# A change to a kernel

A Trainium2 kernel in raw Bass. Each change is traced through the code before it is run; then its result is given, and at the end why.

## The inputs

From the reference program:

~~~python
D_MODEL = 1024
BATCH = 1
SEQ = 1024
DEPTH = 1
DEC_BATCH = 8
DEC_SEQ = 4
PAST_LEN = 8192
PAGE_SIZE = 128
S5_WIDTH = D_MODEL // 4
S5_GROUP = 16
S5_GROUPS = S5_WIDTH // S5_GROUP
S5_STATE = 64
S5_DT_MIN = 1e-3
S5_DT_MAX = 1e-1
RW_WIDTH = D_MODEL // 2
RW_HEAD = 64
RW_HEADS = RW_WIDTH // RW_HEAD
RW_DECAY_LORA = 32
RW_AAA_LORA = 32
RW_GATE_LORA = 64
RW_COLS = 3 * RW_WIDTH + RW_DECAY_LORA + RW_AAA_LORA + RW_GATE_LORA
RW_SPLITS = (RW_WIDTH, 2 * RW_WIDTH, 3 * RW_WIDTH, 3 * RW_WIDTH + RW_DECAY_LORA,
             3 * RW_WIDTH + RW_DECAY_LORA + RW_AAA_LORA)
RW_GN_EPS = 1e-5 * RW_HEAD
HG_WIDTH = D_MODEL // 4
HG_HEAD = 64
HG_HEADS = HG_WIDTH // HG_HEAD
HG_CHUNK = 16
HG_GATE_FLOOR = 1e-30
N_BRANCH = 3
IN_COLS = S5_WIDTH + RW_COLS + 4 * HG_WIDTH + N_BRANCH * D_MODEL
D_FF = 256 * ((8 * D_MODEL // 3 + 255) // 256)
CONV_W = 3
RMS_EPS = 1e-6
F32 = jnp.float32
kernel_name = 'hybrid_s5_rwkv7_hgrn2_convffn_step'
~~~

The reference program's inputs, by name, type and shape:

~~~text
x_prompt: float32 [1, 1024, 1024]
x_sample: float32 [8, 4, 1024]
c_prompt: float32 [1, 1024]
c_sample: float32 [8, 1024]
state_s5: float32 [1, 8, 16, 64, 2]
state_rwkv_shift: float32 [1, 8, 1664]
state_rwkv: float32 [1, 8, 8, 64, 64]
state_hgrn: float32 [1, 8, 4, 64, 64]
state_ffn_conv: float32 [1, 8, 2, 5632]
w_ada: float32 [1, 1024, 6144]
b_ada: float32 [1, 6144]
g_mix: float32 [1, 1024]
g_ffn: float32 [1, 1024]
w_in: float32 [1, 1024, 6016]
s5_lambda_re: float32 [1, 16, 64]
s5_lambda_im: float32 [1, 16, 64]
s5_log_dt: float32 [1, 16]
s5_b_re: float32 [1, 16, 64, 16]
s5_b_im: float32 [1, 16, 64, 16]
s5_c_re: float32 [1, 16, 16, 64]
s5_c_im: float32 [1, 16, 16, 64]
s5_d: float32 [1, 256]
s5_w_glu: float32 [1, 256, 256]
s5_b_glu: float32 [1, 256]
rw_mu: float32 [1, 1664]
rw_w0: float32 [1, 512]
rw_w2: float32 [1, 32, 512]
rw_a0: float32 [1, 512]
rw_a2: float32 [1, 32, 512]
rw_g2: float32 [1, 64, 512]
rw_k_k: float32 [1, 512]
rw_k_a: float32 [1, 512]
rw_r_k: float32 [1, 8, 64]
rw_ln_w: float32 [1, 512]
rw_ln_b: float32 [1, 512]
hg_lb: float32 [1, 256]
hg_norm: float32 [1, 256]
w_lift_a: float32 [1, 256, 1024]
w_lift_b: float32 [1, 512, 1024]
w_lift_c: float32 [1, 256, 1024]
w_out: float32 [1, 1024, 1024]
w_up: float32 [1, 1024, 5632]
conv_w: float32 [1, 3, 5632]
conv_b: float32 [1, 5632]
w_down: float32 [1, 2816, 1024]
final_g: float32 [1024]
~~~

## The kernel

This version passes the check below. Parts that the changes do not touch are left out, as marked.

~~~python
import math
from contextlib import ExitStack
import concourse.bass as bass
from concourse import mybir
F32 = mybir.dt.float32
BF16 = mybir.dt.bfloat16
ALU = mybir.AluOpType
ACT = mybir.ActivationFunctionType
MUL, ADD, SUB, MAX = ALU.mult, ALU.add, ALU.subtract, ALU.max
P = 128
D = 1024
KT = D // P
TP = 1024
NS, LS = 8, 4
TS = NS * LS
T = TP + TS
DS = 4
MP = TP // DS
M = T // DS
G, GW = 3, T // 3
NSEQ = 1 + NS
SW = 256
NJ = 8
RC = 1664
RT = RC // P
HW = 256
FF = 2816
FT = FF // P
RCH = 64
NC = TP // RCH
DC = slice(TP, T)
RN = TP // RCH + 1
STEPS = TP // RCH + 1
LEVELS = 6
C_DECAY = math.exp(-0.5)
TWO_PI_HI = 6.28125
TWO_PI_LO = 2 * math.pi - 6.28125
ROUND = 12582912.0
PI_SAFE = 3.1415925
RMS_EPS = 1e-6
GN_EPS = 1e-5 * 64
RING_OUT = 10 * G + 8 + 4 * G + 13 * G
RING_UP = RING_OUT + 8 * G
N_SMALL = 24
HK0 = 4
HALVES = ((0, 12), (12, 22))
ROWS = (
# ... lines 48 to 53 left out
def gate_tiles(c):
    return (2 * c, 2) if c < 4 else (4 + c, 1) if c < 8 else (12 + 3 * (c - 8), 3)
def fill_parts(q):
    return [(m // KT, m % KT) for m in range(2 * KT * q // 10, 2 * KT * (q + 1) // 10)]
# ... lines 58 to 71 left out
def trunk(nc, I, O):
    ctx = ExitStack()
    def sb(name, shape, dt=F32):
        return ctx.enter_context(nc.sbuf_tensor(name, shape, dt))
    with ctx:
        XQ = 9
        hT = sb("hT", [P, KT, T])
        Y = sb("Y", [P, KT, T])
        W = sb("W", [P, 2, 4096])
        PAR = sb("PAR", [P, 3, P])
        MOD = sb("MOD", [P, 48, NSEQ])
        GSC = sb("GSC", [P, 2, KT, NSEQ])
# ... lines 84 to 102 left out
        AR = 24220
        arena = sb("arena", [P, AR])
        def carve(off, *shape):
            n = math.prod(shape)
            assert off + n <= AR, (off, shape)
            a = arena[:, off:off + n]
            if len(shape) == 1:
                return a
            names = "abcd"[:len(shape)]
            return a.rearrange(f"p ({' '.join(names)}) -> p {' '.join(names)}", **dict(zip(names, shape)))
        ps = ctx.enter_context(nc.psum_tensor("ps", [P, 8, 512], F32))
        pb = [ps[:, i, :] for i in range(8)]
        sems = {}
        def sem(name):
            if name not in sems:
                sems[name] = ctx.enter_context(nc.semaphore(name))
            return sems[name]
        def par(name, j=0, n=1, lo=0, hi=P):
            for t, rows in enumerate(ROWS):
                at = 0
                for nm, k in rows:
                    if nm == name:
                        return PAR[lo:hi, t, at + j:at + j + n]
                    at += k
            raise KeyError(name)
# ... lines 128 to 139 left out
        FIR = carve(0, NJ, DS, 32)
        wglu = carve(1024, 2, SW)
        ZH = carve(2112, 4, 2, T)
        fine, coarse = ZH[:, 2, 0, 0:1024], ZH[:, 2, 1, 0:64]
        U4 = carve(11328, NJ, M)
        SS = carve(13440, 2, NJ, M + 1)
        BB = carve(13440, 2, NJ, DS, 32)
        C0 = carve(15488, 2, NJ, 32)
        BRI = carve(16000, 2, NJ, 16)
        CRI = carve(16256, 2, 2, 2, 64)
        BBt = carve(16768, 2, NJ, 16)
        CB = carve(17024, 2, NJ, 16)
        CT = carve(17280, 2, NJ, 16)
# ... lines 153 to 157 left out
        GY = carve(21840, 2, NJ, DS, 32)
# ... lines 159 to 162 left out
        KS = carve(10560, T)
        E1, E2, E3, E4, E5, E6 = (carve(11616 + o, n) for o, n in ((0, 528), (528, 264), (792, 128), (920, 64),
                                                                   (984, 32), (1016, 16)))
        att = carve(12672, T)
        Vtok, Ktok = carve(13728, NC + 1, RCH), carve(14816, NC + 1, RCH)
        HK = carve(14816, T)
        Vseq = carve(15904, NS, RCH)
        Sc = carve(16416, NC, RCH)
        Sd = carve(17440, 2, NS, RCH)
        Sdo = carve(18464, NS, RCH)
        Hn = carve(18976, T)
        Z = [carve(1065 * i, 1065) for i in range(4)]
        ARp = carve(4260, RN, 2, RCH)
# ... lines 176 to 180 left out
        LA = carve(17700, 8, 2, RCH)
        KA = carve(18724, 8, 2, RCH)
# ... lines 183 to 188 left out
        PC = carve(22628, 16 + NS)
# ... lines 190 to 195 left out
        SR = C1[:, 0:512].rearrange("p (a b) -> p a b", a=8)
        SO = C1[:, 0:576].rearrange("p (a b) -> p a b", a=9)
        MG = carve(10496, KT, T)
# ... lines 199 to 202 left out
        UL = 2 + TP + 6 * NS
# ... lines 204 to 217 left out
        def wsrc(kind, c):
# ... lines 219 to 233 left out
            if kind == "lift":
                cs = slice(512 * c, 512 * (c + 1))
                return [(0, 2, 512, I["w_lift_a"][0][:, cs]), (1024, 4, 512, I["w_lift_b"][0][:, cs]),
                        (3072, 2, 512, I["w_lift_c"][0][:, cs])]
            if kind == "out":
                return [(0, 8, 512, I["w_out"][0][:, c * 512:(c + 1) * 512])]
# ... lines 240 to 249 left out
        def wslot(i, off, n, cols):
            return W[:, i % 2, off:off + n * cols].rearrange("p (k c) -> p k c", k=n)
        def gcol(g):
            return slice(g * GW, (g + 1) * GW)
        def xrows(i):
            return P if i < 8 else TS
        def xsrc(i):
            return I["x_prompt"][0][P * i:P * (i + 1), :] if i < 8 else I["x_sample"].rearrange("n t d -> (n t) d")
        def xrow(i):
            return Y[0:P, i, 0:D] if i < 8 else xr[0:TS, 0, :]
        gst = Z[0][:, 0:T].rearrange("p (b t) -> p b t", b=3)
        gates = nc.dram_tensor("gates", [24, P, T], F32, kind="Internal").ap()
        fine = fine.rearrange("p (r j t) -> p r j t", r=2, j=NJ)
        coarse = coarse.rearrange("p (r j t) -> p r j t", r=2, j=NJ)
        ctab, stab, mtab = (Y[:, 2:8, :].rearrange("p a b -> p (a b)")[:, NJ * M * i:NJ * M * (i + 1)] for i in range(3))
        res_t = sb("res_t", [P, TS])
        ldt = sb("ldt", [NJ, 2])
        pflag = sb("pflag", [P, 1])
        LT = [C1[:, 512 * i:512 * i + 512].rearrange("p (c t) -> p c t", c=8) for i in range(2)]
        flag = sb("flag", [P, 1])
        def lt_count(j, bt, l):
            return 10 * j + 5 * bt + l
        def hg_group(n):
            return (n // 6, n % 6) if n < 24 else (n // 3 - 4, n % 3)
        def tk_count(j, bt):
            return 8 * j + 4 * bt
        def half_of(h):
            return slice(64 * h, 64 * h + 64)
        def low_half(h):
            return slice(64 * h, 64 * h + TS)
        def side(c, h):
            return half_of(h)
        def wide(b):
            return ps[:, b:b + 3, :].rearrange("p b t -> p (b t)")
        block = ctx.enter_context(nc.Block())
        @block.sync
        def _(sp):
            n_small = [0]
            def small(dst, src):
                n_small[0] += 1
                sp.dma_start(dst, src).then_inc(sem("small_in"), 16)
            def vec(a):
                while len(a.shape) > 1:
                    a = a[0] if a.shape[0] == 1 else a.rearrange("a b -> (a b)")
                return a.rearrange("(r c) -> r c", c=P)
            sp.dma_start(crow[0:1, :], I["c_prompt"]).then_inc(sem("c_in"), 16)
            sp.dma_start(crow[1:NSEQ, :], I["c_sample"]).then_inc(sem("c_in"), 16)
            def weights(i):
                k, c, _ = chunks[i]
                if i >= 2:
                    sp.wait_ge(sem("gemm_done"), signals[i - 1])
                for off, n, cols, src in wsrc(k, c):
                    sp.dma_start(wslot(i, off, n, cols), src.rearrange("(k p) c -> p k c", p=P))\
                        .then_inc(sem(f"w_in{i % 2}"), 16)
            for i in range(4):
                sp.dma_start(xrow(i), xsrc(i)).then_inc(sem("x_in0"), 16)
# ... lines 306 to 322 left out
            def load_x(i):
                sp.dma_start(xr[0:xrows(i), i % 2, :], xsrc(i)).then_inc(sem(f"x_in{i % 2}"), 16)
# ... lines 325 to 339 left out
            for t in range(2):
                for h in range(2):
                    sp.dma_start(Sd[half_of(h), t],
                                 I["state_hgrn"][0][:, 2 * t + h].rearrange("n k v -> k n v")).then_inc(sem("hs_in"), 16)
            for i in range(index[("ada", 4)], index[("rkv", 0)] + 1):
# ... lines 345 to 384 left out
        def _(pool):
            done = [0]
            def step(ins):
                done[0] += 1
                ins.then_inc(sem("pool_step"), 1)
                pool.wait_ge(sem("pool_step"), done[0])
# ... lines 391 to 395 left out
            for q in range(4):
                qp = slice(32 * q, 32 * q + 32)
                step(pool.affine_select(out=sel[qp, :], in_=sel[qp, :], compare_op=ALU.not_equal, fill=1.0, base=0,
                                        pattern=[[-1, NSEQ]], channel_multiplier=1))
            pool.memset(ones[:], 1.0).then_inc(sem("consts_ready"), 1)
# ... lines 401 to 406 left out
            for h in range(2):
                hp = slice(64 * h, 64 * h + 64)
                step(pool.affine_select(out=idS[hp], in_=idS[hp], compare_op=ALU.not_equal, fill=1.0, base=0,
                                        pattern=[[-1, RCH]], channel_multiplier=1))
# ... lines 411 to 421 left out
                for l in range(LEVELS):
                    B = 1 << l
# ... lines 424 to 452 left out
            for h in range(2):
                ct, st = prompt(j4(ctab, h)), prompt(j4(stab, h))
                A = [coarse[:, r, 4 * h:4 * h + 4, :].unsqueeze(3).to_broadcast([P, 4, 4, 64]) for r in range(2)]
                B = [fine[:, r, 4 * h:4 * h + 4, :].unsqueeze(2).to_broadcast([P, 4, 4, 64]) for r in range(2)]
# ... lines 457 to 469 left out
            def out(name, dst, src):
                stored[name] = stored.get(name, 0) + 16
                pool.dma_start(dst, src).then_inc(sem(name), 16)
# ... lines 473 to 515 left out
        def _(pe):
            readers = {}
            last_read = {}
            def take(*banks):
                for b in banks:
                    if b in last_read:
                        pe.wait_ge(sem(last_read[b][0]), last_read[b][1])
            def give(name, *banks):
                readers[name] = readers.get(name, 0) + 1
                for b in banks:
                    last_read[b] = (name, readers[name])
            def mm(out, lhsT, rhs, start=True, stop=True):
                return nc.tensor.matmul(out, lhsT, rhs, start=start, stop=stop, skip_group_check=True)
            def turn(out, in_):
                n = in_.shape[0]
                return nc.tensor.transpose(out, in_, ident[0:n, 0:n])
            ring = [0]
            def gemm(w, c0, nk, rhs, reader):
                for g in range(G):
                    b = ring[0] % 6
                    ring[0] += 1
                    take(b)
                    for k in range(nk):
                        m = mm(pb[b][:, 0:GW], w[:, k, c0:c0 + P], rhs(k)[:, gcol(g)], k == 0, k == nk - 1)
                    m.then_inc(sem("gemm_done"), 1)
                    give(reader, b)
            def arrived(i):
                pe.wait_ge(sem(f"w_in{i % 2}"), loads[i])
            def gates_part(c, n, k0, k1, b=None):
                b = 6 + n % 2 if b is None else b
                if k0 == 0:
                    arrived(index[("gate", c)])
                    take(b)
                w8 = wslot(index[("gate", c)], 0, 8, P * gate_tiles(c)[1])
                for k in range(k0, k1):
                    m = mm(pb[b][:, 0:GW], w8[:, k, P * (n // G):P * (n // G + 1)], hT[:, k, gcol(n % G)],
                           k == 0, k == KT - 1)
                if k1 == KT:
                    m.then_inc(sem("gemm_done"), 1)
                    give("gate_ev", b)
# ... lines 556 to 583 left out
            def ada_rows(c, b):
                i = index[("ada", c)]
                arrived(i)
                w = wslot(i, 0, 8, 512)
                take(b)
                for h in range(2):
                    for q in range(4):
                        m = mm(pb[b][32 * q:32 * q + 32, :], cs32[:, 4 * h + q, :], w[:, 4 * h + q, :], h == 0, h == 1)
                m.then_inc(sem("gemm_done"), 1)
                give("ada_ev", b)
            def ada_cols(c, b):
                pe.wait_ge(sem("ada_ev"), c + 1)
                rows_, at = (adaT, 4 * c) if c < 4 else (adaT2, 0)
                if c >= 4:
                    take(b)
                for q in range(4):
                    t = at + q
                    m = mm(pb[b][:, NSEQ * t:NSEQ * (t + 1)], rows_[:, c % 2, P * q:P * (q + 1)], sel[:, :])
                m.then_inc(sem("ada_done"), 1)
                if c >= 4:
                    give("mod_rest", b)
# ... lines 605 to 621 left out
            def norm(n):
                pe.wait_ge(sem("acc_ready"), n)
                take(0, 1, 2)
                for g in range(G):
                    m = mm(pb[g][:, 0:GW], ones[:], (None, sq2, sq3)[n][:, 1, gcol(g)])
                m.then_inc(sem("sq_done"), 1)
                give("rstd_ready", 0, 1, 2)
# ... lines 629 to 659 left out
            take(7)
            def rep4(b, cols, lhsT, rhs, start=True, stop=True):
                for p_ in range(DS):
                    m = mm(pb[b][32 * p_:32 * p_ + 32, cols], lhsT, rhs, start, stop)
                return m
            for q in range(4):
                m = rep4(7, slice(2 * q, 2 * q + 2), ident[:, 32 * q:32 * q + 32], par("s5_d", 0, 2))
            m.then_inc(sem("ct_turned"), 1)
            give("ct_ev", 7)
            misc = [0]
            def misc_bank():
                misc[0] += 1
                take(6 + misc[0] % 2)
                return 6 + misc[0] % 2
            def hg_tiles(c, *tiles):
                i = index[("hg", c)]
                arrived(i)
                for q in tiles:
                    gemm(wslot(i, 0, 8, 512), P * q, 8, h, "z_ev")
            hg_tiles(0, 0, 1, 2, 3)
            pe.wait_ge(sem("s5_set"), 3)
            for a in range(2):
# ... lines 682 to 684 left out
                for j in range(4 * a, 4 * a + 4):
                    o = P * (j % 4)
                    for ri in range(2):
                        rep4(b, slice(o, o + 32), BB[:, ri, j, 0, :], C0[:, ri, j, :], ri == 0, ri == 1)
                    for ri in range(2):
                        m = rep4(b, slice(o + 32, o + P), BB[:, ri, j, 0, :],
                                 GY[:, ri, j, 0:3, :].rearrange("p l c -> p (l c)"), ri == 0, ri == 1)
                m.then_inc(sem("ct_turned"), 1)
# ... lines 693 to 700 left out
            def y5(half):
                pe.wait_ge(sem("ct_ev"), 4)
                pe.wait_ge(sem("s5_scanned"), half + 1)
                for j in range(4 * half, 4 * half + 4):
                    b = misc_bank()
                    for ri in range(2):
                        mm(pb[b][:, 0:M], GY[:, ri, j, :, :].rearrange("p l c -> p (l c)"), SS[:, ri, j, 0:M],
                           ri == 0, False)
                    mm(pb[b][:, 0:M], FIR[:, j, :, :].rearrange("p o c -> p (o c)"), U4[:, j, :], False, True)\
                        .then_inc(sem("y5_done"), 1)
                    give("y5_ev", b)
            hg_tiles(1, 0, 1)
            y5(0)
            hg_tiles(1, 2)
            y5(1)
            for q in range(4):
                b = misc_bank()
                for r in range(4):
                    m = turn(pb[b][0:NSEQ, P * r:P * (r + 1)], ls5[:, q // 2, 4 * (q % 2) + r, :])
                m.then_inc(sem("s5_lturned"), 1)
                give("s5_rows", b)
            hg_tiles(1, 3)
            def to_tokens(src, b):
                take(b, b + 1, b + 2)
                for c in range(NC):
                    for hh in range(2):
                        mm(wide(b)[side(c, hh), RCH * c:RCH * (c + 1)], src[half_of(hh), RCH * c:RCH * (c + 1)],
                           idS[half_of(hh), :])
                for hh in range(2):
                    m = mm(wide(b)[low_half(hh), TP:TP + RCH], src[half_of(hh), DC], idS[half_of(hh), :])
                m.then_inc(sem("tok_done"), 1)
                give("tok_ev", b, b + 1, b + 2)
            def values_turned(t):
                pe.wait_ge(sem("z_ev"), 8 * G)
                to_tokens(ZH[:, 2, t, :], 0)
            def keys_turned(t):
                pe.wait_ge(sem("lv_ready"), 8 * t + 8)
                to_tokens(KS, 0)
            def level(t, l):
                b = 0 if l % 2 == 0 else 3
                pe.wait_ge(sem("lv_ready"), 8 * t + l + 2)
                take(b, b + 1, b + 2)
                qp = ZH[:, 0, t, :]
                for c in range(NC):
                    cs = slice(RCH * c, RCH * (c + 1))
                    for hh in range(2):
                        m = mm(wide(b)[side(c, hh), cs], KS[half_of(hh), cs], qp[half_of(hh), cs])
                if l < 2:
                    for hh in range(2):
                        m = mm(wide(b)[low_half(hh), DC], KS[half_of(hh), DC], qp[half_of(hh), DC])
                m.then_inc(sem("lv_done"), 1)
                give("lv_ev", b, b + 1, b + 2)
            def updates(t):
                pe.wait_ge(sem("tok_ev"), 2 * t + 2)
                pe.wait_ge(sem("vseq_ready"), t + 1)
                take(3, 4, 5)
                for c in range(NC):
                    for hh in range(2):
                        mm(wide(3)[half_of(hh), RCH * c:RCH * (c + 1)], Ktok[side(c, hh), c, :], Vtok[side(c, hh), c, :])
                for hh in range(2):
                    m = mm(pb[5][half_of(hh), :], Ktok[low_half(hh), NC, :],
                           Vseq[low_half(hh), :, :].rearrange("p n v -> p (n v)"))
                m.then_inc(sem("u_done"), 1)
                give("u_ev", 3, 4, 5)
            def outputs(t):
                pe.wait_ge(sem("lv_ev"), 7 * t + 7)
                pe.wait_ge(sem("hg_states"), t + 1)
                take(0, 1, 2)
                qp = ZH[:, 0, t, :]
                for c in range(NC):
                    cs = slice(RCH * c, RCH * (c + 1))
                    for hh in range(2):
                        hp = half_of(hh)
                        mm(wide(0)[hp, cs], Vtok[side(c, hh), c, :], att[side(c, hh), cs], True, c == 0)
                        if c:
                            mm(wide(0)[hp, cs], Sc[hp, c - 1, :], qp[hp, cs], False, True)
                for hh in range(2):
                    hp = half_of(hh)
                    mm(pb[2][hp, 0:TS], Vtok[low_half(hh), NC, :], att[low_half(hh), DC], True, False)
                    for n in range(NS):
                        ds = slice(LS * n, LS * (n + 1))
                        m = mm(pb[2][hp, ds], Sd[hp, t, n, :], qp[hp, TP:T][:, ds], False, n == NS - 1)
                m.then_inc(sem("o_done"), 1)
                give("o_ev", 0, 1, 2)
            def head_sums(t):
                pe.wait_ge(sem("hsq_ready"), t + 1)
                take(3, 4, 5)
                for g in range(G):
                    m = mm(pb[3 + g][:, 0:GW], hones[:], HK[:, gcol(g)])
                m.then_inc(sem("hn_done"), 1)
                give("hn_ev", 3, 4, 5)
            def gate(*ns):
                for n in ns:
                    gates_part(*hg_group(n), 0, KT)
            values_turned(0)
            pe.wait_ge(sem("s5_in"), 16 * 7)
            pe.wait_ge(sem("y5_ev"), NJ)
            for m_ in range(2):
                for g in range(G):
                    b = misc_bank()
# ... lines 801 to 835 left out
            def heads(fn):
                for hh in range(2):
                    m = fn(slice(64 * hh, 64 * hh + 64))
                return m
            for j in range(4):
# ... lines 841 to 916 left out
                        def half_mm(b, lhsT, rhs, half):
                            for c in range(4 * half, 4 * half + 4):
                                m = heads(lambda hp: mm(pb[b][hp, 64 * (c % 4):64 * (c % 4) + 64],
                                                        lhsT[hp, c, :], rhs[hp, c, :]))
                            return m
# ... lines 922 to 957 left out
                    def ahead(c):
                        bu, bd = (4, 6)[c % 2], (5, 1)[c % 2]
                        take(bu, bd)
                        heads(lambda hp: mm(pb[bu][hp, 0:64], XT[hp, c, :], X[hp, c, :], True, False))
                        heads(lambda hp: mm(pb[bd][hp, 0:64], Kt_[hp, c, :], Vt[hp, c, :], True, False))
# ... lines 963 to 975 left out
                        def y_state(hp):
                            o = pb[7][hp, 64 * c:64 * c + 64]
                            mm(o, S0[hp, :], ARp[hp, ci, 1, :], True, False)
                            return mm(o, Vt[hp, c, :], KA[hp, c, 1, :], False, False)
# ... lines 980 to 1015 left out
                def dg(hp):
                    mm(pb[0][hp, 0:64], GTs[hp, 0, :], idS[hp, :], True, False)
                    return mm(pb[0][hp, 0:64], dLK[hp, 1, 0, :], dT[hp, 0, :], False, True)
# ... lines 1019 to 1033 left out
                def dds(hp):
                    mm(pb[5][hp, :], dT[hp, 1, :], Um[hp, :, :].rearrange("p a b -> p (a b)"), True, False)
                    return mm(pb[5][hp, :], dT[hp, 2, :], Vm[hp, :, :].rearrange("p a b -> p (a b)"), False, True)
# ... lines 1037 to 1039 left out
                def dy(hp):
                    mm(pb[7][hp, 0:64], Ub[hp, :], dLK[hp, 0, 1, :], True, False)
                    return mm(pb[7][hp, 0:64], dT[hp, 0, :], dLK[hp, 1, 1, :], False, True)
# ... lines 1043 to 1101 left out
            def last_rows(n):
                pe.wait_ge(sem("cob_ready"), n + 1)
                take(7)
                for q in range(4):
                    m = turn(pb[7][0:18, P * q:P * (q + 1)], cob[:, q, :])
                m.then_inc(sem("cob_turned"), 1)
                give("conv_rows", 7)
# ... lines 1109 to 1144 left out
        def _(act):
            done = [0]
            def step(ins):
                done[0] += 1
                ins.then_inc(sem("act_step"), 1)
                act.wait_ge(sem("act_step"), done[0])
            def copy(out, in_):
                return nc.scalar.activation(out, in_, ACT.Copy)
# ... lines 1153 to 1157 left out
            def evac_x(base, beside=()):
                for i in range(XQ):
                    n = xrows(i)
                    if i in beside:
                        beside[i]()
                    for half in range(2):
                        b = 2 * (i % 3) + half
                        act.wait_ge(sem("x_half" if half == 0 else "x_turned"), XQ * base + i + 1)
                        copy((xT if base else hT)[:, 4 * half:4 * half + 4, P * i:P * i + n],
                             pb[b][:, :].rearrange("p (q t) -> p q t", q=4)[:, :, 0:n]).then_inc(sem("x_ev"), 1)
            def root(buf, n, scale=1.0, preload=True):
                if preload:
                    nc.scalar.preload_act_table_set("natural_log_exp_and_others")
                act.wait_ge(sem("var_ready"), n)
                step(nc.scalar.activation(buf, buf, ACT.Ln, scale=scale))
                nc.scalar.activation(buf, buf, ACT.Exp, scale=-0.5).then_inc(sem("rs_ready"), 1)
            def ada_copy(c, b):
                act.wait_ge(sem("gemm_done"), signals[index[("ada", c)] + 1])
                if c >= 2:
                    act.wait_ge(sem("ada_done"), c - 1)
                copy((adaT if c < 4 else adaT2)[:, c % 2, :], pb[b][:, :]).then_inc(sem("ada_ev"), 1)
            def ada_mod(c, b):
                act.wait_ge(sem("ada_done"), c + 1)
                for q in range(4):
                    t = 4 * c + q
                    m = nc.scalar.activation(MOD[:, t, :], pb[b][:, NSEQ * q:NSEQ * (q + 1)], ACT.Identity,
                                             bias=par("b_ada", t))
                m.then_inc(sem("mod_rest"), 1)
# ... lines 1186 to 1195 left out
            V = lambda k: s5v[:, k, :]
# ... lines 1197 to 1206 left out
            def modulate(n, k):
                nc.scalar.activation(hT[:, k, 0:TP], hT[:, k, 0:TP], ACT.Identity, scale=GSC[:, n, k, 0:1],
                                     bias=MOD[:, 24 * n + k, 0:1]).then_inc(sem("hp_ready"), 1)
            def norm(n):
                root(rstd2, (1, 12, 13)[n])
                if n == 2:
                    return
                act.wait_ge(sem("gsc_ready"), n + 1)
                for k in range(KT):
                    act.wait_ge(sem("xn_ready"), XQ + k + 1)
                    modulate(n, k)
# ... lines 1218 to 1223 left out
            def z_evac(dst_of, fn, count):
                for g in range(G):
                    b = ring[0] % 6
                    ring[0] += 1
                    act.wait_ge(sem("gemm_done"), count + g + 1)
                    for ins in dst_of(g, pb[b], fn):
                        m = ins
                    m.then_inc(sem("z_ev"), 1)
            def compact(dst):
                def go(g, bank, fn):
                    yield nc.scalar.activation(dst[:, gcol(g)], bank[:, 0:GW], fn)
                return go
            def split(prompt, decode):
                def go(g, bank, fn):
                    n = min(GW, TP - g * GW)
                    yield nc.scalar.activation(prompt[:, g * GW:g * GW + n], bank[:, 0:n], fn)
                    if n < GW:
                        yield nc.scalar.activation(decode, bank[:, n:GW].rearrange("p (a b) -> p a b", b=LS), fn)
                return go
# ... lines 1243 to 1247 left out
            def y5_gelu(half):
                for j in range(4 * half, 4 * half + 4):
                    act.wait_ge(sem("y5_done"), j + 1)
                    q, src = slice(32 * (j % 4), 32 * (j % 4) + 32), pb[6 + (2 * NJ + j + 1) % 2]
                    for o in range(DS):
                        m = nc.scalar.activation(Y[q, j // 4, o::DS], src[32 * o:32 * o + 32, 0:M], ACT.Gelu_apprx_tanh)
                    m.then_inc(sem("y5_ev"), 1)
# ... lines 1255 to 1267 left out
            def save_gate(c, n, bank):
                u = gate_n[0]
                gate_n[0] += 1
                tile, g = gate_tiles(c)[0] + n // G, n % G
                stage = gst[:, u % 3, :]
                act.wait_ge(sem("gemm_done"), signals[index[("gate", c)]] + n + 1)
                if u >= 3:
                    act.wait_ge(sem(f"gate_saved{u % 3}"), 16 * (u // 3))
                nc.scalar.activation(stage, bank[:, 0:GW], ACT.Sigmoid).then_inc(sem("gate_ev"), 1)
                act.wait_ge(sem("gate_ev"), u + 1)
                act.dma_start(gates[tile, :, gcol(g)], stage).then_inc(sem(f"gate_saved{u % 3}"), 16)
            def tokens(t, i, dst):
                act.wait_ge(sem("tok_done"), 2 * t + i + 1)
                copy(dst[:, :, :].rearrange("p c t -> p (c t)"), wide(0)[:, 0:TP + RCH]).then_inc(sem("tok_ev"), 1)
            def gate(*ns):
                for n in ns:
                    c, k = hg_group(n)
                    save_gate(c, k, pb[6 + k % 2])
            tokens(0, 0, Vtok)
            for m_ in range(2):
                for g in range(G):
                    n = G * m_ + g
                    act.wait_ge(sem("glu_done"), n + 1)
                    nc.scalar.activation(sg5[:, m_, gcol(g)], pb[6 + (3 * NJ + 4 + n + 1) % 2][:, 0:GW], ACT.Sigmoid,
                                         bias=par("s5_b_glu", m_)).then_inc(sem("glu_ev"), 1)
            for t in range(2):
                if t:
# ... lines 1295 to 1302 left out
                act.wait_ge(sem("o_done"), t + 1)
                nc.scalar.activation(HK, wide(0)[:, 0:T], ACT.Square).then_inc(sem("hsq_ready"), 1)
                gate(12 * t + 9)
                root(Hn, 2 + t)
# ... lines 1307 to 1317 left out
            def zplace(z):
                return split(z[:, 1:1 + TP], z[:, 1 + TP:1065].rearrange("p (n t) -> p n t", t=LS + 1)[:, :, 1:])
# ... lines 1320 to 1327 left out
            for j in range(4):
# ... lines 1329 to 1335 left out
                act.wait_ge(sem("sum_done"), 7 * j + 1)
                nc.scalar.activation(three(T1), bank3(0), ACT.Sigmoid, bias=par("rw_w0", j)).then_inc(sem("lora_ev"), 1)
                act.wait_ge(sem("sum_done"), 7 * j + 2)
                nc.scalar.activation(three(T2), bank3(3), ACT.Sigmoid, bias=par("rw_a0", j)).then_inc(sem("lora_ev"), 1)
                act.wait_ge(sem("kraw_ready"), j + 1)
                nc.scalar.activation(Y[:, 2 + j, :], T3, ACT.Square).then_inc(sem("ksq_ready"), 1)
# ... lines 1342 to 1388 left out
            def rows_out(n):
                act.wait_ge(sem("cob_turned"), n + 1)
                if n >= 2:
                    act.wait_ge(sem(f"conv_stored{n % 2}"), 64 * (n // 2))
                copy(cvr[0:18, n % 2, :], pb[7][0:18, :]).then_inc(sem("conv_rows"), 1)
# ... lines 1394 to 1450 left out
        def _(dve):
            counts = {}
            v = nc.vector
            def step(ins, name="dve_step"):
                counts[name] = counts.get(name, 0) + 1
                ins.then_inc(sem(name), 1)
                dve.wait_ge(sem(name), counts[name])
# ... lines 1458 to 1460 left out
            def tt(out, a, b, op):
                return v.tensor_tensor(out, a, b, op)
            def stt(out, a, s, b, op0, op1):
                return v.scalar_tensor_tensor(out=out, in0=a, scalar=s, in1=b, op0=op0, op1=op1)
            step(v.memset(xrs, 1.0))
# ... lines 1466 to 1477 left out
            V = lambda k: s5v[:, k, :]
# ... lines 1479 to 1496 left out
            def scales(n):
                gb = par(("g_mix", "g_ffn")[n], 0, KT).unsqueeze(2).to_broadcast([P, KT, NSEQ])
                step(stt(GSC[:, n], MOD[:, 24 * n + 8:24 * n + 16, :], 1.0, gb, ADD, MUL), "gsc_ready")
            def root(n):
                step(v.memset(flag[:], 0.0), "var_ready")
                dve.wait_ge(sem("rs_ready"), n)
            def squares(n, k):
                one, acc = (None, sq2, sq3)[n][:, 0, :], (None, sq2, sq3)[n][:, 1, :]
                x = xT[:, k, :]
                step(tt(one if k else acc, x, x, MUL))
                if k:
                    step(tt(acc, acc, one, ADD), "acc_ready" if k == KT - 1 else "dve_step")
            def normed(n):
                rs = rstd2
                dve.wait_ge(sem("sq_done"), n)
                step(v.tensor_scalar(three(rs), bank3(0), 1.0 / D, RMS_EPS, MUL, ADD), "rstd_ready")
                root((1, 12, 13)[n])
                for k in range(KT):
                    if n == 2:
                        step(stt(hT[:, k, :], xT[:, k, :], par("final_g", k), rs, MUL, MUL))
                    else:
                        step(tt(hT[:, k, :], xT[:, k, :], rs, MUL), "xn_ready")
            def shifted(n):
                d = hT[:, :, TP:T].rearrange("p k (n t) -> p k n t", t=LS)
                step(tt(d, d, GSC[:, n, :, 1:].unsqueeze(3).to_broadcast([P, KT, NS, LS]), MUL))
                step(tt(d, d, MOD[:, 24 * n:24 * n + KT, 1:].unsqueeze(3).to_broadcast([P, KT, NS, LS]), ADD))
                dve.wait_ge(sem("hp_ready"), HK0 + KT * n)
                step(v.memset(flag[:], 0.0), "h_ready")
# ... lines 1525 to 1551 left out
            WR, WI = 14, 19
# ... lines 1553 to 1565 left out
            step(tt(V(1), V(1), V(1), MUL))
            step(v.tensor_copy(wpw[:, 0, 0], cs))
            step(v.tensor_copy(wpw[:, 0, 1], sn))
            for l in range(1, 10):
# ... lines 1570 to 1572 left out
                step(tt(wpw[:, l, 0], V(3), V(2), SUB))
                step(stt(wpw[:, l, 1], c, 2.0, s, MUL, MUL))
            step(v.memset(flag[:], 0.0), "s5_set")
            flat3 = lambda x: x.rearrange("p a b c -> p (a b c)")
# ... lines 1577 to 1588 left out
            def powers(x, l0):
                w = [s5v[:, k + l0:k + l0 + DS, :].rearrange("p l j -> p j l").unsqueeze(3)
                     .to_broadcast([P, NJ, DS, 16]) for k in (WR, WI)]
                xx = [x[:, ri].unsqueeze(2).to_broadcast([P, NJ, DS, 16]) for ri in range(2)]
                for k, (a, b) in enumerate(((0, 0), (1, 1), (0, 1), (1, 0))):
                    step(tt(prods[:, k], xx[a], w[b], MUL))
            powers(CB, 0)
            for gi in range(2):
                hp, cols = slice(64 * gi, 64 * gi + 64), slice(16 * gi, 16 * gi + 16)
                step(tt(BB[hp, 0, :, :, cols], prods[hp, 0], prods[hp, 1], SUB))
                step(tt(BB[hp, 1, :, :, cols], prods[hp, 2], prods[hp, 3], ADD))
# ... lines 1600 to 1613 left out
            for gi in range(2):
                hp = slice(64 * gi, 64 * gi + 64)
                step(v.tensor_copy(CT[hp].rearrange("p r (a b) c -> p (r a) b c", a=2), cps[hp, :, :, gi, :]),
                     "dve_step" if gi == 0 else "ct_ev")
            dve.wait_ge(sem("ct_turned"), 2)
            step(v.tensor_copy(ddv.rearrange("p (a q) -> p a q", a=2), pb[7][:, 0:8].rearrange("p (q a) -> p a q", a=2)), "ct_ev")
            powers(CT, 1)
            for gi in range(2):
                hp, cols = slice(64 * gi, 64 * gi + 64), slice(16 * gi, 16 * gi + 16)
                step(tt(GY[hp, 0, :, :, cols], prods[hp, 0], prods[hp, 1], SUB))
                step(stt(GY[hp, 1, :, :, cols], prods[hp, 2], -1.0, prods[hp, 3], MUL, SUB))
                step(v.tensor_copy(C0[hp, 0, :, cols], CT[hp, 0]))
                step(v.tensor_scalar(C0[hp, 1, :, cols], CT[hp, 1], -1.0, None, MUL))
# ... lines 1627 to 1635 left out
            for a in range(2):
                dve.wait_ge(sem("ct_turned"), a + 3)
                kern = pb[(10 * G - 4 * G + a) % 6].rearrange("p (j l c) -> p j l c", j=4, l=DS)
                js = slice(4 * a, 4 * a + 4)
                for p_ in range(DS):
                    qp, o = slice(32 * p_, 32 * p_ + 32), DS - 1 - p_
                    if p_:
                        step(v.tensor_copy(FIR[qp, js, o + 1:DS, :], kern[qp, :, 1:p_ + 1, :]))
                    step(tt(FIR[qp, js, o, :], kern[qp, :, 0, :], dI[qp, js, :], ADD), "ct_ev" if p_ == DS - 1 else "dve_step")
            dve.wait_ge(sem("tab_ready"), 2)
            tab = lambda x, h: x[:, 4 * M * h:4 * M * (h + 1)]
            m3 = lambda x: x.rearrange("p (j m) -> p j m", j=4)
            for h in range(2):
                js = slice(4 * h, 4 * h + 4)
                tc, ts, mg = (tab(x, h) for x in (ctab, stab, mtab))
                dve.wait_ge(sem("e_ev"), 8 * (h + 1))
# ... lines 1652 to 1681 left out
            def gated(t):
                f_ = ZH[:, 1, t, :]
                step(v.tensor_scalar(f_, f_, low[:, 3, t:t + 1], low[:, 0, t:t + 1], MUL, ADD))
                step(v.tensor_scalar(KS, f_, -1.0, 1.0, MUL, ADD), "lv_ready")
                step(v.tensor_scalar(f_, f_, 1e-30, None, MAX))
            def pick(mask, b, decode):
                if decode:
                    step(v.copy_predicated(att[:, DC], mask[:, 0:TS].bitcast(words), wide(b)[:, DC]))
                step(v.copy_predicated(chunks_of(att), over(mask, NC), chunks_of(wide(b))), "lv_ev")
            def levels(t):
                qp, E = ZH[:, 0, t, :], (ZH[:, 1, t, :], E1, E2, E3, E4, E5, E6)
                dve.wait_ge(sem("lv_done"), 7 * t + 1)
                step(tt(qp, qp, E[0], MUL), "lv_ready")
                pick(idS[:], 3, True)
                for l in range(LEVELS):
                    n, r = (T if l < 2 else TP), 1 << l
                    pair = lambda x: x[:, 0:n].rearrange("p (b i r) -> p b i r", i=2, r=r)
                    e = E[l][:, 0:n // r].rearrange("p (b i) -> p b i", i=2)
                    left, right = (e[:, :, i].unsqueeze(2).to_broadcast([P, n // (2 * r), r]) for i in range(2))
                    dve.wait_ge(sem("lv_done"), 7 * t + l + 2)
                    step(tt(pair(qp)[:, :, 1], pair(qp)[:, :, 1], left, MUL))
                    step(tt(pair(KS)[:, :, 0], pair(KS)[:, :, 0], right, MUL), "lv_ready")
                    step(tt(E[l + 1][:, 0:n // (2 * r)], e[:, :, 0], e[:, :, 1], MUL))
                    pick(m_lt[:, l, :], 0 if l % 2 == 0 else 3, l < 2)
            def carried(t):
                dve.wait_ge(sem("hs_in"), 64)
                if t:
                    dve.wait_ge(sem("hg_stored"), 64)
                step(tt(Sdo[:], Sd[:, t], E2[:, 256:264].unsqueeze(2).to_broadcast([P, NS, RCH]), MUL))
                dve.wait_ge(sem("u_done"), t + 1)
                u = chunks_of(wide(3))
                step(v.tensor_copy(Sc[:, 0, :], u[:, 0]))
                for c in range(1, NC):
                    step(stt(Sc[:, c, :], Sc[:, c - 1, :], E6[:, c:c + 1], u[:, c], MUL, ADD),
                         "hg_states" if c == NC - 1 else "dve_step")
                step(tt(Sdo[:].rearrange("p n v -> p (n v)"), Sdo[:].rearrange("p n v -> p (n v)"), pb[5], ADD), "u_ev")
            def scaled(t):
                dve.wait_ge(sem("z_ev"), 10 * G)
                dve.wait_ge(sem("hn_done"), t + 1)
                step(v.tensor_scalar(three(Hn), bank3(3), 1.0 / 64, RMS_EPS, MUL, ADD), "hn_ev")
                root(2 + t)
                y = Y[:, 6 + t, :]
                step(stt(y, wide(0)[:, 0:T], par("hg_norm", t), Hn, MUL, MUL), "o_ev")
                step(tt(y, y, ZH[:, 3, t, :], MUL), "hg_done")
            dve.wait_ge(sem("y5_done"), NJ)
            step(v.memset(att[:], 0.0))
            dve.wait_ge(sem("z_ev"), 6 * G)
            for t in range(2):
                if t == 0:
                    gated(0)
                dve.wait_ge(sem("tok_ev"), 2 * t + 1)
                step(tt(Vseq[:], Vtok[:, NC, :].unsqueeze(1).to_broadcast([P, NS, RCH]),
                        m4[:, :].unsqueeze(2).to_broadcast([P, NS, RCH]), MUL), "vseq_ready")
                levels(t)
                carried(t)
                if t == 0:
                    gated(1)
                    dve.wait_ge(sem("glu_ev"), 2 * G)
                    for a in range(2):
                        step(tt(Y[:, a, :], Y[:, a, :], sg5[:, a, :], MUL))
                    dve.wait_ge(sem("s5_stored"), 32)
                scaled(t)
            dve.wait_ge(sem("hg_stored"), 128)
            zcur = lambda z: (z[:, 1:1 + TP], z[:, 1 + TP:1065].rearrange("p (n t) -> p n t", t=LS + 1)[:, :, 1:])
            zprev = lambda z: (z[:, 0:TP], z[:, 1 + TP:1065].rearrange("p (n t) -> p n t", t=LS + 1)[:, :, 0:LS])
            pads = lambda x: (x[:, 0:16, :], dec4(x[:, 16, 0:TS]))
            flat = lambda x: (x[:, 0:TP], dec4(x[:, TP:T]))
            chunked = lambda x: (x[:, 0:TP].rearrange("p (c t) -> p c t", t=RCH), dec4(x[:, TP:T]))
            def mix(z, tile, tmp, dst, name):
                step(v.memset(z[:, 0:1], 0.0))
                sc = z[:, 1 + TP:1065].rearrange("p (n t) -> p n t", t=LS + 1)
                step(v.tensor_copy(sc[:, :, 0], shT[:, tile, :]))
                for o, a, b in zip(flat(tmp), zprev(z), zcur(z)):
                    step(tt(o, a, b, SUB))
                step(v.tensor_copy(shO[:, tile, 0:1], z[:, TP:TP + 1]))
                step(v.tensor_copy(shO[:, tile, 1:], sc[:, :, LS]), "sho_ready")
                for i, (o, a, b) in enumerate(zip(dst, flat(tmp), zcur(z))):
                    if len(o.shape) == 3 and len(a.shape) == 2:
                        a, b = (x.rearrange("p (c t) -> p c t", t=RCH) for x in (a, b))
                    step(stt(o, a, par("rw_mu", tile), b, MUL, ADD), name if i else "dve_step")
            dve.wait_ge(sem("z_ev"), 11 * G)
            mix(Z[0], 12, Kc, flat(Lx), "lora_mixed")
# ... lines 1764 to 1774 left out
            for j in range(4):
# ... lines 1776 to 1781 left out
                mix(Z[3], 8 + j, C1, pads(Vp), "mixed")
                step(v.tensor_scalar(T3, Kc, par("rw_k_k", j), None, MUL), "kraw_ready")
                dve.wait_ge(sem("lora_ev"), 2 * j + 1)
                step(v.tensor_tensor_scan(C1, resets[:], T1, 0.0, MUL, ADD))
# ... lines 1786 to 1790 left out
                root(4 + 2 * j)
                step(stt(T3, T3, 2.0 ** 15, Y[:, 2 + j, :], MUL, MUL))
                dve.wait_ge(sem("decays"), 3 * (j + 1))
                for o, a, b in zip(pads(pc(0)), chunked(T3), chunked(T1)):
                    step(stt(o, a, -1.0, b, MUL, MUL))
                step(tt(T1, T3, T2, MUL))
                for o, a, b in zip(pads(Bp), chunked(T1), chunked(C1)):
                    step(tt(o, a, b, MUL))
                step(v.tensor_scalar(T2, T2, 1.0, par("rw_k_a", j), SUB, MUL))
                step(stt(Kc, T2, 1.0, Kc, ADD, MUL))
                for o, a, b in zip(pads(Kp), chunked(Kc), chunked(C1)):
                    step(tt(o, a, b, MUL))
# ... lines 1803 to 1805 left out
                step(v.tensor_copy(PC[:, 16:16 + NS], chunked(C2)[1][:, :, LS - 1]))
                step(stt(Rc, Rc, par("rw_r_k", j), Kc, MUL, MUL), "rk_ready")
                step(v.memset(S2[:, 0, :], 0.0), "pads_ready")
                dve.wait_ge(sem("sum_done"), 7 * j + 4)
# ... lines 1810 to 1812 left out
                for bt in range(2):
# ... lines 1814 to 1828 left out
                    for l in range(1, last + 1):
                        n = lt_count(j, bt, l)
                        for half in range(2):
                            hc = slice(4 * half, 4 * half + 4)
                            dve.wait_ge(sem("zt_done"), 2 * (n - 1) + half + 1)
                            zx = pb[2 + half][:, 0:256].rearrange("p (c t) -> p c t", c=4)
# ... lines 1835 to 1838 left out
                    for c in range(8):
# ... lines 1840 to 1846 left out
                        dve.wait_ge(sem("ds_done"), n + 1)
                        step(stt(S1, pb[(5, 1)[c % 2]][:, 0:64], PC[:, ci:ci + 1], SPc, MUL, ADD), "ds_ev")
                    dve.wait_ge(sem("ry_done"), 3 * j + bt + 1)
                    y = Y[:, 2 + j, :]
# ... lines 1851 to 1964 left out
def build(nc, args):
    I = dict(zip(_INS, args[:len(_INS)]))
    O = dict(zip(("y_p", "y_s", "s5_p", "sh_p", "rw_p", "hg_p", "cv_p", "s5_s", "sh_s", "rw_s", "hg_s", "cv_s"),
                 args[len(_INS):]))
    trunk(nc, I, O)
_INS = ['x_prompt', 'x_sample', 'c_prompt', 'c_sample', 'state_s5', 'state_rwkv_shift', 'state_rwkv', 'state_hgrn',
# ... lines 1971 to 1974 left out
_OUTS = [((1, 1024, 1024), 'float32'), ((8, 4, 1024), 'float32'),
# ... lines 1976 to 1979 left out
def kernel(**inputs):
# ... lines 1981 to 1986 left out
    for name in _INS:
        a = _np.ascontiguousarray(inputs[name])
        arrays[f"in_{name}_dram"] = a
        args.append(nc.dram_tensor(f"in_{name}_dram", a.shape, _mybir.dt.from_np(a.dtype), kind="ExternalInput").ap())
    for i, (shape, dtype) in enumerate(_OUTS):
        dt = _mybir.dt.from_np(_np.dtype(dtype))
        args.append(nc.dram_tensor(f"out_{i}_dram", shape, dt, kind="ExternalOutput").ap())
# ... lines 1994 to 1997 left out
~~~

## The check

Each version is built for the chip and then run in the instruction-level simulator with its race detector on. The run must end, and the outputs must be finite and agree with the reference within bounds. A version can fail by a data race, a semaphore race, a deadlock, NaN or inf, wrong values, a read of memory that it has not written, or a refusal by the build. The simulator fills memory that was never written with NaN and refuses most reads of bytes that still belong to an earlier tile.

## Change 1, to the kernel above

~~~diff
--- before.py
+++ after.py
@@ -278,7 +278,11 @@
         def low_half(h):
             return slice(64 * h, 64 * h + TS)
         def side(c, h):
-            return half_of(h)
+            return half_of(h if c % 2 == 0 else 1 - h)
+        def pos(c):
+            return NC // 2 * (c % 2) + c // 2
+        def pcol(c):
+            return slice(RCH * pos(c), RCH * (pos(c) + 1))
         def wide(b):
             return ps[:, b:b + 3, :].rearrange("p b t -> p (b t)")
         block = ctx.enter_context(nc.Block())
@@ -724,7 +728,7 @@
                 take(b, b + 1, b + 2)
                 for c in range(NC):
                     for hh in range(2):
-                        mm(wide(b)[side(c, hh), RCH * c:RCH * (c + 1)], src[half_of(hh), RCH * c:RCH * (c + 1)],
+                        mm(wide(b)[side(c, hh), pcol(c)], src[half_of(hh), RCH * c:RCH * (c + 1)],
                            idS[half_of(hh), :])
                 for hh in range(2):
                     m = mm(wide(b)[low_half(hh), TP:TP + RCH], src[half_of(hh), DC], idS[half_of(hh), :])
@@ -744,7 +748,7 @@
                 for c in range(NC):
                     cs = slice(RCH * c, RCH * (c + 1))
                     for hh in range(2):
-                        m = mm(wide(b)[side(c, hh), cs], KS[half_of(hh), cs], qp[half_of(hh), cs])
+                        m = mm(wide(b)[side(c, hh), pcol(c)], KS[half_of(hh), cs], qp[half_of(hh), cs])
                 if l < 2:
                     for hh in range(2):
                         m = mm(wide(b)[low_half(hh), DC], KS[half_of(hh), DC], qp[half_of(hh), DC])
@@ -756,7 +760,7 @@
                 take(3, 4, 5)
                 for c in range(NC):
                     for hh in range(2):
-                        mm(wide(3)[half_of(hh), RCH * c:RCH * (c + 1)], Ktok[side(c, hh), c, :], Vtok[side(c, hh), c, :])
+                        mm(wide(3)[half_of(hh), pcol(c)], Ktok[side(c, hh), pos(c), :], Vtok[side(c, hh), pos(c), :])
                 for hh in range(2):
                     m = mm(pb[5][half_of(hh), :], Ktok[low_half(hh), NC, :],
                            Vseq[low_half(hh), :, :].rearrange("p n v -> p (n v)"))
@@ -764,16 +768,19 @@
                 give("u_ev", 3, 4, 5)
             def outputs(t):
                 pe.wait_ge(sem("lv_ev"), 7 * t + 7)
-                pe.wait_ge(sem("hg_states"), t + 1)
                 take(0, 1, 2)
                 qp = ZH[:, 0, t, :]
                 for c in range(NC):
-                    cs = slice(RCH * c, RCH * (c + 1))
+                    for hh in range(2):
+                        m = mm(wide(0)[half_of(hh), pcol(c)], Vtok[side(c, hh), pos(c), :], att[side(c, hh), pcol(c)],
+                               c < 2, False)
+                m.then_inc(sem("o_part"), 1)
+                pe.wait_ge(sem("o_part"), t + 1)
+                pe.wait_ge(sem("hg_states"), t + 1)
+                for c in range(1, NC):
                     for hh in range(2):
                         hp = half_of(hh)
-                        mm(wide(0)[hp, cs], Vtok[side(c, hh), c, :], att[side(c, hh), cs], True, c == 0)
-                        if c:
-                            mm(wide(0)[hp, cs], Sc[hp, c - 1, :], qp[hp, cs], False, True)
+                        mm(wide(0)[hp, pcol(c)], Sc[hp, c - 1, :], qp[hp, RCH * c:RCH * (c + 1)], False, True)
                 for hh in range(2):
                     hp = half_of(hh)
                     mm(pb[2][hp, 0:TS], Vtok[low_half(hh), NC, :], att[low_half(hh), DC], True, False)
@@ -1710,9 +1717,9 @@
                 step(tt(Sdo[:], Sd[:, t], E2[:, 256:264].unsqueeze(2).to_broadcast([P, NS, RCH]), MUL))
                 dve.wait_ge(sem("u_done"), t + 1)
                 u = chunks_of(wide(3))
-                step(v.tensor_copy(Sc[:, 0, :], u[:, 0]))
+                step(v.tensor_copy(Sc[:, 0, :], u[:, pos(0)]))
                 for c in range(1, NC):
-                    step(stt(Sc[:, c, :], Sc[:, c - 1, :], E6[:, c:c + 1], u[:, c], MUL, ADD),
+                    step(stt(Sc[:, c, :], Sc[:, c - 1, :], E6[:, c:c + 1], u[:, pos(c)], MUL, ADD),
                          "hg_states" if c == NC - 1 else "dve_step")
                 step(tt(Sdo[:].rearrange("p n v -> p (n v)"), Sdo[:].rearrange("p n v -> p (n v)"), pb[5], ADD), "u_ev")
             def scaled(t):
@@ -1721,7 +1728,12 @@
                 step(v.tensor_scalar(three(Hn), bank3(3), 1.0 / 64, RMS_EPS, MUL, ADD), "hn_ev")
                 root(2 + t)
                 y = Y[:, 6 + t, :]
-                step(stt(y, wide(0)[:, 0:T], par("hg_norm", t), Hn, MUL, MUL), "o_ev")
+                step(stt(y[:, DC], wide(0)[:, DC], par("hg_norm", t), Hn[:, DC], MUL, MUL))
+                for i in range(2):
+                    half = slice(TP // 2 * i, TP // 2 * (i + 1))
+                    part = lambda x: x[:, half].rearrange("p (c t) -> p c t", t=RCH)
+                    step(stt(y[:, 0:TP].rearrange("p (c i t) -> p i c t", i=2, t=RCH)[:, i], part(wide(0)),
+                             par("hg_norm", t), part(Hn), MUL, MUL), "o_ev" if i else "dve_step")
                 step(tt(y, y, ZH[:, 3, t, :], MUL), "hg_done")
             dve.wait_ge(sem("y5_done"), NJ)
             step(v.memset(att[:], 0.0))
~~~

### Trace

1. The hunks, in order.
 - Helpers: `side(c, h)` now swaps halves for odd c. `pos(c)` = 8·(c%2) + c//2 and `pcol(c)` are new.
 - `to_tokens`: output columns become `pcol(c)`, banks b and b+1.
 - `level`: output columns become `pcol(c)`.
 - `updates`: output at `pcol(c)` of banks 3/4; `Ktok` and `Vtok` indexed by `pos(c)`.
 - `outputs`: split into an attention pass (start flag `c < 2`) and a state pass, with new semaphore `o_part` between; `hg_states` is awaited later.
 - `carried`: `u[:, pos(c)]`.
 - `scaled`: one instruction becomes three, un-permuting into `y`.

2. Index map. NC = 1024/64 = 16. c=0 gives pos 0 (columns 0:64, bank +0); c=1 gives pos 8 (512:576, bank +1); c=7 gives 11; c=14 gives 7 (448:512); c=15 gives 15 (960:1024). It is a bijection on 0..15, with even chunks in the first bank and odd chunks in the second. No 64-column block straddles a 512-column bank, and the third bank holds only decode columns.

3. `to_tokens`. Does any bank × quadrant receive writes from two row tiles with nothing between? Even c: rows `half_of(hh)` go to output half hh in bank b. Odd c: rows `half_of(hh)` go to half 1-hh in bank b+1. So bank b+1, half 0 is always fed by rows 64:128, and half 1 by rows 0:64; each half of each bank has one row tile. Decode goes to bank b+2 with rows hh to `low_half(hh)`, unchanged. The Trainium skill's PSUM page names different row tiles in one bank × quadrant as the TensorE-against-TensorE danger, and that does not arise here. Earlier writes are separated by `take(b, b + 1, b + 2)`, which waits for a reader.

4. Is a tile with rows at 64 and output at partition 0 legal? Under the Trainium skill's TensorE page, row position comes from the operands' start and column position from the output's start, at 0/32/64/96, and the two compose. Both operands start together: `src[half_of(hh)]` with `idS[half_of(hh)]`. Legal.

5. Who reads the tokens? ACT copies `wide(0)[:, 0:TP + RCH]` flat into `dst`, 17·64 = 1088 columns. `Vtok[side(c,hh), pos(c)]` therefore holds chunk c of head hh. For c=1, hh=0: bank 1, partitions 64:128, slot 8. `updates` and `outputs` read `Vtok[side(c, hh), pos(c), :]`, the same place. `Vseq` uses `Vtok[:, NC, :]`, slot 16, untouched.

6. `level`. Scores of c, hh land at `side(c,hh)`, `pcol(c)`. For c=1, hh=0 that is partitions 64:128, columns 512:576. `pick` applies one mask over all NC chunks with `over(mask, NC)` and copies `chunks_of(wide(b))` to `chunks_of(att)` position for position. Could the mask differ between halves or chunks? The mask has no chunk index. `idS` is set per 64-partition half by the same pattern; `m_lt` is built in partly left-out lines, but both heads in both halves need the same within-chunk mask. `att` is thus permuted like the banks. The E factors act on `qp` and `KS`, which stay in natural order. Single row tile per bank half again holds.

7. `updates`. Chunk c: contraction over tokens at `side(c,hh)`, both operands on the same partitions, output `half_of(hh)` at `pcol(c)`. For odd c, bank 4 half hh is always fed by rows 1-hh; bank 3 by rows hh; bank 5 by `low_half(hh)`. Each is a lone start=True product, so clearing neighbours' bits harms nothing. `carried` reads `u[:, pos(c)]`: c=0 slot 0, c=1 slot 8, c=15 slot 15. `E6[:, c]` and `Sc[:, c]` remain natural, so the recurrence order is right.

8. `outputs`, written bits. c=0: start clears bank 0 for the quadrants of half hh; c=1 does so for bank 1. c=2 (pos 1, bank 0, columns 64:128) has start False on cleared bits, so it overwrites and sets them; likewise c=3 at 576:640 and on to c=15. Could c=1's start clear c=0's bits? It is in another bank. The hh=1 start touches only quadrants 2 and 3. The later state matmuls, start False, find bits set and add. c=0 gets no state term, as before.

9. Stop flags: chunk 0's block never gets stop=True. Does that matter? `mm` passes `skip_group_check=True`, and the PSUM page says `last_mm` has no effect. Closed.

10. `outputs`, row tiles. Attention for odd c writes bank 1, half hh from rows 1-hh. The state pass writes the same place from rows hh: a different row tile. What orders them? `m.then_inc(sem("o_part"), 1)` sits on c=15, hh=1, and `pe.wait_ge(sem("o_part"), t + 1)` follows. The TensorE page says matmuls complete in program order and a single increment on the last is sound. Values: t=0 waits 1, t=1 waits 2, one increment each; no other incrementer is visible and no deadlock follows. Within the state pass every output half hh comes from rows hh.

11. The moved `hg_states` wait. The first pass reads `Vtok` and `att` and writes banks 0 and 1. `att` is covered by `lv_ev` at 7t+7, the last pick; `Vtok` by the `tok_ev` wait inside `updates` (call order lies in left-out lines), which DVE's `u_done` wait ahead of `hg_states` also presumes. Banks are covered by `take(0, 1, 2)`. `Sc` and `Sd` are read only after `hg_states`; `carried` waits `hs_in` before `Sd`. Meanwhile DVE reads banks 3 to 5, disjoint. At t=1, `att` is rewritten only after `scaled(0)`, which waits `hn_done`, itself behind `o_done`.

12. The state operand: `qp[hp, RCH * c:RCH * (c + 1)]` is natural, with `Sc[hp, c - 1]`. c=1 uses `Sc[0]`, c=15 uses `Sc[14]`. Correct.

13. `scaled`. ACT squares `wide(0)[:, 0:T]` into `HK`, permuted; `head_sums` sums partitions only within head halves, column by column, so `Hn` is permuted the same way. Heads sit on `half_of(hh)` in the output for every c, so `hones` and `par("hg_norm", t)` remain right. For i=0, columns 0:512 view as 8×64, destination `(c i t)` at i=0: chunks 0,2,..,14. For i=1, 512:1024 go to chunks 1,3,..,15. Matches pos. Decode columns 1024:1056 copy straight. Together 32+512+512 = 1056, all of `y` before the multiply by natural-order `ZH[:, 3, t, :]`.

14. Operands and counts there: one PSUM input, one SBUF input, [P,8,64] shapes on all three, legal for DVE. `o_ev` is raised once per t, on i=1, after the two earlier reads have been waited on by `step`; `give("o_ev", 0, 1, 2)` still counts one.

15. Weighing. Every producer and consumer of the permuted layout visible agrees. Left-out lines around the head loop could matter if they also used these columns, and nothing indicates so. The riskiest new access is the state pass adding into bank 1 from another row tile; the `o_part` wait closes it, and `c < 2` keeps the bits right. The forecast is a pass.

Verdict before the run: it passes the check (chance of passing: 88 in 100).

### Result

The version passed the check. It also gave the right result on a Trainium2 chip.

## Why change 1 passed

A near version failed with a data race:

~~~text
PsumBankConflict: PSUM bank conflict (core 0): PE WRITE(ps) and the earlier PE WRITE(ps) both use PSUM bank 0, partitions 64-95, and nothing orders them: the earlier instruction is PE instruction #622 and engine PE is only synchronized with PE instructions through #620. PSUM collision: two Tensor Engine matmuls from different row tiles (stationary operands at SBUF partitions 64 and 0, tiling mode 64x64) write the same PSUM bank quadrant (partitions 64-127 and 64-127) without ordering. The PE array runs different row tiles of one tiling mode concurrently; on trn2 this is NRT error 1004 (PSUM_COLLISION) at 4 or more fp32 columns per matmul and silently wrong sums at 1-2 columns.
[cut]
~~~

From that version to this one:

~~~diff
--- before.py
+++ after.py
@@ -280,4 +280,8 @@
         def side(c, h):
             return half_of(h if c % 2 == 0 else 1 - h)
+        def pos(c):
+            return NC // 2 * (c % 2) + c // 2
+        def pcol(c):
+            return slice(RCH * pos(c), RCH * (pos(c) + 1))
         def wide(b):
             return ps[:, b:b + 3, :].rearrange("p b t -> p (b t)")
@@ -725,5 +729,5 @@
                 for c in range(NC):
                     for hh in range(2):
-                        mm(wide(b)[side(c, hh), RCH * c:RCH * (c + 1)], src[half_of(hh), RCH * c:RCH * (c + 1)],
+                        mm(wide(b)[side(c, hh), pcol(c)], src[half_of(hh), RCH * c:RCH * (c + 1)],
                            idS[half_of(hh), :])
                 for hh in range(2):
@@ -745,5 +749,5 @@
                     cs = slice(RCH * c, RCH * (c + 1))
                     for hh in range(2):
-                        m = mm(wide(b)[side(c, hh), cs], KS[half_of(hh), cs], qp[half_of(hh), cs])
+                        m = mm(wide(b)[side(c, hh), pcol(c)], KS[half_of(hh), cs], qp[half_of(hh), cs])
                 if l < 2:
                     for hh in range(2):
@@ -757,5 +761,5 @@
                 for c in range(NC):
                     for hh in range(2):
-                        mm(wide(3)[half_of(hh), RCH * c:RCH * (c + 1)], Ktok[side(c, hh), c, :], Vtok[side(c, hh), c, :])
+                        mm(wide(3)[half_of(hh), pcol(c)], Ktok[side(c, hh), pos(c), :], Vtok[side(c, hh), pos(c), :])
                 for hh in range(2):
                     m = mm(pb[5][half_of(hh), :], Ktok[low_half(hh), NC, :],
@@ -765,14 +769,17 @@
             def outputs(t):
                 pe.wait_ge(sem("lv_ev"), 7 * t + 7)
-                pe.wait_ge(sem("hg_states"), t + 1)
                 take(0, 1, 2)
                 qp = ZH[:, 0, t, :]
                 for c in range(NC):
-                    cs = slice(RCH * c, RCH * (c + 1))
+                    for hh in range(2):
+                        m = mm(wide(0)[half_of(hh), pcol(c)], Vtok[side(c, hh), pos(c), :], att[side(c, hh), pcol(c)],
+                               c < 2, False)
+                m.then_inc(sem("o_part"), 1)
+                pe.wait_ge(sem("o_part"), t + 1)
+                pe.wait_ge(sem("hg_states"), t + 1)
+                for c in range(1, NC):
                     for hh in range(2):
                         hp = half_of(hh)
-                        mm(wide(0)[hp, cs], Vtok[side(c, hh), c, :], att[side(c, hh), cs], True, c == 0)
-                        if c:
-                            mm(wide(0)[hp, cs], Sc[hp, c - 1, :], qp[hp, cs], False, True)
+                        mm(wide(0)[hp, pcol(c)], Sc[hp, c - 1, :], qp[hp, RCH * c:RCH * (c + 1)], False, True)
                 for hh in range(2):
                     hp = half_of(hh)
@@ -1711,7 +1718,7 @@
                 dve.wait_ge(sem("u_done"), t + 1)
                 u = chunks_of(wide(3))
-                step(v.tensor_copy(Sc[:, 0, :], u[:, 0]))
+                step(v.tensor_copy(Sc[:, 0, :], u[:, pos(0)]))
                 for c in range(1, NC):
-                    step(stt(Sc[:, c, :], Sc[:, c - 1, :], E6[:, c:c + 1], u[:, c], MUL, ADD),
+                    step(stt(Sc[:, c, :], Sc[:, c - 1, :], E6[:, c:c + 1], u[:, pos(c)], MUL, ADD),
                          "hg_states" if c == NC - 1 else "dve_step")
                 step(tt(Sdo[:].rearrange("p n v -> p (n v)"), Sdo[:].rearrange("p n v -> p (n v)"), pb[5], ADD), "u_ev")
@@ -1722,5 +1729,10 @@
                 root(2 + t)
                 y = Y[:, 6 + t, :]
-                step(stt(y, wide(0)[:, 0:T], par("hg_norm", t), Hn, MUL, MUL), "o_ev")
+                step(stt(y[:, DC], wide(0)[:, DC], par("hg_norm", t), Hn[:, DC], MUL, MUL))
+                for i in range(2):
+                    half = slice(TP // 2 * i, TP // 2 * (i + 1))
+                    part = lambda x: x[:, half].rearrange("p (c t) -> p c t", t=RCH)
+                    step(stt(y[:, 0:TP].rearrange("p (c i t) -> p i c t", i=2, t=RCH)[:, i], part(wide(0)),
+                             par("hg_norm", t), part(Hn), MUL, MUL), "o_ev" if i else "dve_step")
                 step(tt(y, y, ZH[:, 3, t, :], MUL), "hg_done")
             dve.wait_ge(sem("y5_done"), NJ)
~~~

The easiest break is two row tiles writing one PSUM bank quadrant. `side(c, h)` crosses halves for odd chunks: output half 1 gets even chunks from rows 64 and odd chunks from rows 0. The near version kept natural columns, `RCH * c:RCH * (c + 1)`, so chunks 0 and 1 shared bank 0. Its message names stationary operands at partitions 64 and 0, both writing 64-127 of bank 0. The likely pair is in `to_tokens`: c=0, hh=1, then c=1, hh=0; the message prints only PE instruction numbers.

Here `pos(c)` gives chunk 0 position 0 and chunk 1 position 8, column 512, the next bank. Even chunks fill the first bank and odd chunks the second, so each half of each bank has one row tile in `to_tokens`, `level` and `updates`.

`outputs` still mixes tiles: bank 1 gets attention terms from rows 1-hh and state terms from rows hh. `pe.wait_ge(sem("o_part"), t + 1)` separates them. Start flag `c < 2` clears each bank's bits once per half, so later blocks overwrite and state terms add. `u[:, pos(c)]` and the split store in `scaled` restore natural order.

The deciding rule, different row tiles of one tiling mode need ordering within one bank quadrant, stands in the message and in the Trainium skill's PSUM page.

The trace in hindsight. The forecast was right. Step 3 decided it by asking which row tile feeds each bank half; steps 7, 8 and 10 closed `updates`, the written bits and the mixed sums. Step 6 assumed what the left-out `over`, `chunks_of` and mask-building lines do, and step 11 left the call order around `updates` and `outputs` open; the pass supports both readings in the simulator. The correct chip result supports the layout and the flags there too. A version without only the `o_part` wait was not run, so no run isolates that wait.

To carry over. When matmul outputs are moved to other partition halves, list for each PSUM bank and quadrant the start partition of every stationary operand that writes it. Where two of one tiling mode differ, look for a separate bank, or for a wait on the completion of the earlier matmul or an explicit drain.
